# Sharing the post-norm scaling of the first two sublayers between the Vector engine and GpSimd

A Trainium2 kernel in raw Bass, reviewed for correctness before it was run.

## The reference

~~~python
import math
import jax
import jax.numpy as jnp
from jax import lax
import numpy as np
D_MODEL = 1024
BATCH = 1
SEQ = 256
DEPTH = 2
CTX_LEN = 256
GRID_W = 64
RMS_EPS = 1e-6
L2_EPS = 1e-6
ROPE_THETA = 10000.0
Q_BLOCK = 128
HEAD_DIM = 64
ATTN_SCALE = HEAD_DIM ** -0.5
DIFF_HEADS = 4
DIFF_V_DIM = 2 * HEAD_DIM
GQA_Q_HEADS = 8
GQA_KV_HEADS = 2
GQA_REP = GQA_Q_HEADS // GQA_KV_HEADS
DIFF_QK_W = DIFF_HEADS * 2 * HEAD_DIM
DIFF_V_W = DIFF_HEADS * DIFF_V_DIM
GQA_Q_W = GQA_Q_HEADS * HEAD_DIM
GQA_KV_W = GQA_KV_HEADS * HEAD_DIM
ATTN_SPLIT_IDX = (DIFF_QK_W, 2 * DIFF_QK_W, 2 * DIFF_QK_W + DIFF_V_W,
                  2 * DIFF_QK_W + DIFF_V_W + GQA_Q_W,
                  2 * DIFF_QK_W + DIFF_V_W + GQA_Q_W + GQA_KV_W)
ATTN_IN_W = 2 * DIFF_QK_W + DIFF_V_W + GQA_Q_W + 2 * GQA_KV_W
ATTN_OUT_W = DIFF_V_W + GQA_Q_W
GDN_HEADS = 8
GDN_HEAD_DIM = 128
GDN_W = GDN_HEADS * GDN_HEAD_DIM
GDN_CONV_K = 4
GDN_CONV_LEFT = 2
GDN_CHUNK = 64
GDN_IN_W = 4 * GDN_W + 4 * GDN_HEADS
FFN_HIDDEN = -(-8 * D_MODEL // (3 * 256)) * 256
kernel_name = "hybrid_diffgqa_gdeltanet_dit_prefix"
def rms_norm(x, g):
    xf = x.astype(jnp.float32)
    y = xf * lax.rsqrt(jnp.mean(xf * xf, axis=-1, keepdims=True) + RMS_EPS)
    return (y * g.astype(jnp.float32)).astype(x.dtype)
def l2_normalize(x):
    xf = x.astype(jnp.float32)
    return xf * lax.rsqrt(jnp.sum(xf * xf, axis=-1, keepdims=True) + L2_EPS)
def modulate(h, shift, scale):
    return h * (1.0 + scale) + shift
def axial_rope_tables(n_tokens, rows):
    row_ids = jnp.repeat(jnp.arange(rows, dtype=jnp.float32), GRID_W)[:n_tokens]
    col_ids = jnp.tile(jnp.arange(GRID_W, dtype=jnp.float32), rows)[:n_tokens]
    axis_dim = HEAD_DIM // 2
    inv_freq = ROPE_THETA ** (-jnp.arange(0, axis_dim, 2, dtype=jnp.float32) / axis_dim)
    ang_r = row_ids[:, None] * inv_freq
    ang_c = col_ids[:, None] * inv_freq
    ang = jnp.concatenate([ang_r, ang_r, ang_c, ang_c], axis=-1)
    return jnp.cos(ang), jnp.sin(ang)
def apply_axial_rope(x, cos, sin):
    shape = (1, cos.shape[0]) + (1,) * (x.ndim - 3) + (cos.shape[1],)
    cos = cos.reshape(shape).astype(x.dtype)
    sin = sin.reshape(shape).astype(x.dtype)
    x1, x2, x3, x4 = jnp.split(x, 4, axis=-1)
    rot = jnp.concatenate([-x2, x1, -x4, x3], axis=-1)
    return x * cos + rot * sin
def sweep_query_blocks(fn, *qs):
    B, L = qs[0].shape[:2]
    n_blk = L // Q_BLOCK
    blocks = tuple(jnp.swapaxes(q.reshape((B, n_blk, Q_BLOCK) + q.shape[2:]), 0, 1) for q in qs)
    out = lax.map(lambda blk: fn(*blk), blocks)
    return jnp.swapaxes(out, 0, 1).reshape((B, L) + out.shape[3:])
def attn_project(h, w_in, qk_g, rope):
    B, L, _ = h.shape
    p = h @ w_in
    dq, dk, dv, gq, gk, gv = jnp.split(p, ATTN_SPLIT_IDX, axis=-1)
    dq = dq.reshape(B, L, DIFF_HEADS, 2, HEAD_DIM)
    dk = dk.reshape(B, L, DIFF_HEADS, 2, HEAD_DIM)
    dv = dv.reshape(B, L, DIFF_HEADS, DIFF_V_DIM)
    gq = rms_norm(gq.reshape(B, L, GQA_KV_HEADS, GQA_REP, HEAD_DIM), qk_g[0])
    gk = rms_norm(gk.reshape(B, L, GQA_KV_HEADS, HEAD_DIM), qk_g[1])
    gv = gv.reshape(B, L, GQA_KV_HEADS, HEAD_DIM)
    if rope is not None:
        cos, sin = rope
        dq = apply_axial_rope(dq, cos, sin)
        dk = apply_axial_rope(dk, cos, sin)
        gq = apply_axial_rope(gq, cos, sin)
        gk = apply_axial_rope(gk, cos, sin)
    return dq, dk, dv, gq, gk, gv
def attend_heads(dq, gq, keys, lam, lam_init, subln_g):
    dk, dv, gk, gv = keys
    B, Q = dq.shape[:2]
    s = jnp.einsum('bqhmd,bthmd->bhmqt', dq, dk) * ATTN_SCALE
    p = jax.nn.softmax(s.astype(jnp.float32), axis=-1)
    a = (p[:, :, 0] - lam * p[:, :, 1]).astype(dv.dtype)
    d_out = jnp.einsum('bhqt,bthe->bqhe', a, dv)
    d_out = rms_norm(d_out, subln_g) * (1.0 - lam_init)
    s = jnp.einsum('bqgrd,btgd->bgrqt', gq, gk) * ATTN_SCALE
    p = jax.nn.softmax(s.astype(jnp.float32), axis=-1).astype(gv.dtype)
    g_out = jnp.einsum('bgrqt,btgd->bqgrd', p, gv)
    return jnp.concatenate([d_out.reshape(B, Q, DIFF_V_W), g_out.reshape(B, Q, GQA_Q_W)], axis=-1)
def even_mixer(h_lat, h_ctx, w_in, w_out, lam_vec, subln_g, qk_g, lam_init, rope, need_ctx):
    lv = lam_vec.astype(jnp.float32)
    lam = jnp.exp(jnp.sum(lv[0] * lv[1])) - jnp.exp(jnp.sum(lv[2] * lv[3])) + lam_init
    cq_d, ck_d, cv_d, cq_g, ck_g, cv_g = attn_project(h_ctx, w_in, qk_g, None)
    lq_d, lk_d, lv_d, lq_g, lk_g, lv_g = attn_project(h_lat, w_in, qk_g, rope)
    ctx_keys = (ck_d, cv_d, ck_g, cv_g)
    all_keys = tuple(jnp.concatenate([kc, kl], axis=1)
                     for kc, kl in zip(ctx_keys, (lk_d, lv_d, lk_g, lv_g)))
    o_lat = sweep_query_blocks(
        lambda dq, gq: attend_heads(dq, gq, all_keys, lam, lam_init, subln_g), lq_d, lq_g)
    y_lat = o_lat @ w_out
    y_ctx = None
    if need_ctx:
        y_ctx = attend_heads(cq_d, cq_g, ctx_keys, lam, lam_init, subln_g) @ w_out
    return y_lat, y_ctx
def short_conv(x, w):
    L = x.shape[1]
    xp = jnp.pad(x, ((0, 0), (GDN_CONV_LEFT, GDN_CONV_K - 1 - GDN_CONV_LEFT), (0, 0)))
    out = xp[:, 0:L] * w[0]
    for j in range(1, GDN_CONV_K):
        out = out + xp[:, j:j + L] * w[j]
    return out
def gdn_project(h, w_in, conv_w, a_log, dt_bias):
    B, L, _ = h.shape
    p = h @ w_in
    qkv, z, a, b = jnp.split(p, (3 * GDN_W, 4 * GDN_W, 4 * GDN_W + 2 * GDN_HEADS), axis=-1)
    qkv = jax.nn.silu(short_conv(qkv, conv_w))
    q, k, v = (t.reshape(B, L, GDN_HEADS, GDN_HEAD_DIM) for t in jnp.split(qkv, 3, axis=-1))
    q = l2_normalize(q) * (GDN_HEAD_DIM ** -0.5)
    k = l2_normalize(k)
    a = a.reshape(B, L, 2, GDN_HEADS).astype(jnp.float32)
    b = b.reshape(B, L, 2, GDN_HEADS).astype(jnp.float32)
    g = -jnp.exp(a_log.astype(jnp.float32)) * jax.nn.softplus(a + dt_bias.astype(jnp.float32))
    beta = jax.nn.sigmoid(b)
    return q, k, v, z.reshape(B, L, GDN_HEADS, GDN_HEAD_DIM), g, beta
def gated_delta_chunked(q, k, v, g, beta, state0):
    B, L, H, DK = q.shape
    DV = v.shape[-1]
    n = L // GDN_CHUNK
    f32 = jnp.float32
    def to_chunks(t):
        return jnp.transpose(t.astype(f32).reshape(B, n, GDN_CHUNK, H, t.shape[-1]), (1, 0, 3, 2, 4))
    qc, kc, vc = to_chunks(q), to_chunks(k), to_chunks(v)
    gc = jnp.transpose(g.astype(f32).reshape(B, n, GDN_CHUNK, H), (1, 0, 3, 2))
    bc = jnp.transpose(beta.astype(f32).reshape(B, n, GDN_CHUNK, H), (1, 0, 3, 2))
    gcum = jnp.cumsum(gc, axis=-1)
    tril = jnp.tril(jnp.ones((GDN_CHUNK, GDN_CHUNK), dtype=bool))
    strict = jnp.tril(jnp.ones((GDN_CHUNK, GDN_CHUNK), dtype=bool), -1)
    diff = gcum[..., :, None] - gcum[..., None, :]
    decay = jnp.where(tril, jnp.exp(jnp.where(tril, diff, 0.0)), 0.0)
    kb = kc * bc[..., None]
    vb = vc * bc[..., None]
    m = jnp.where(strict, jnp.einsum('nbhid,nbhjd->nbhij', kb, kc) * decay, 0.0)
    eye = jnp.eye(GDN_CHUNK, dtype=f32)
    tmat = lax.linalg.triangular_solve(eye + m, jnp.broadcast_to(eye, m.shape),
                                       left_side=True, lower=True, unit_diagonal=True)
    u = jnp.einsum('nbhij,nbhjd->nbhid', tmat, vb)
    w = jnp.einsum('nbhij,nbhjd->nbhid', tmat, kb * jnp.exp(gcum)[..., None])
    def step(S, xs):
        q_i, k_i, u_i, w_i, g_i, dec_i = xs
        attn = jnp.einsum('bhid,bhjd->bhij', q_i, k_i) * dec_i
        v_new = u_i - jnp.einsum('bhid,bhde->bhie', w_i, S)
        o = (jnp.einsum('bhid,bhde->bhie', q_i * jnp.exp(g_i)[..., None], S)
             + jnp.einsum('bhij,bhje->bhie', attn, v_new))
        g_last = g_i[..., -1]
        S = (S * jnp.exp(g_last)[..., None, None]
             + jnp.einsum('bhid,bhie->bhde', k_i * jnp.exp(g_last[..., None] - g_i)[..., None], v_new))
        return S, o
    S, o = lax.scan(step, state0.astype(f32), (qc, kc, u, w, gcum, decay))
    o = jnp.transpose(o, (1, 0, 3, 2, 4)).reshape(B, L, H, DV)
    return o.astype(v.dtype), S
def odd_mixer(h_lat, h_ctx, w_in, conv_w, a_log, dt_bias, norm_g, w_out, need_ctx):
    cq, ck, cv, cz, cg, cb = gdn_project(h_ctx, w_in, conv_w, a_log, dt_bias)
    lq, lk, lv, lz, lg, lb = gdn_project(h_lat, w_in, conv_w, a_log, dt_bias)
    B = h_lat.shape[0]
    s0 = jnp.zeros((B, GDN_HEADS, GDN_HEAD_DIM, GDN_HEAD_DIM), jnp.float32)
    flip = lambda t: jnp.flip(t, axis=1)
    o_cf, s_f = gated_delta_chunked(cq, ck, cv, cg[:, :, 0], cb[:, :, 0], s0)
    o_lf, _ = gated_delta_chunked(lq, lk, lv, lg[:, :, 0], lb[:, :, 0], s_f)
    o_cb, s_b = gated_delta_chunked(flip(cq), flip(ck), flip(cv), flip(cg[:, :, 1]), flip(cb[:, :, 1]), s0)
    o_lb, _ = gated_delta_chunked(flip(lq), flip(lk), flip(lv), flip(lg[:, :, 1]), flip(lb[:, :, 1]), s_b)
    def readout(o, z):
        o = rms_norm(o, norm_g) * jax.nn.silu(z)
        return o.reshape(o.shape[0], o.shape[1], GDN_W) @ w_out
    y_lat = readout(o_lf + flip(o_lb), lz)
    y_ctx = readout(o_cf + flip(o_cb), cz) if need_ctx else None
    return y_lat, y_ctx
def swiglu(h, w_gate_up, w_down):
    gate, up = jnp.split(h @ w_gate_up, 2, axis=-1)
    return (jax.nn.silu(gate) * up) @ w_down
def setup_inputs(seed: int = 0) -> dict:
    key = jax.random.key(seed)
    ks = jax.random.split(key, 20)
    f32 = jnp.float32
    n_even = (DEPTH + 1) // 2
    n_odd = DEPTH // 2
    def nrm(k, shape, scale):
        return jax.random.normal(k, shape, f32) * scale
    x = nrm(ks[0], (BATCH, SEQ, D_MODEL), 1.0)
    c = nrm(ks[1], (BATCH, D_MODEL), 1.0)
    ctx = nrm(ks[2], (BATCH, CTX_LEN, D_MODEL), 1.0)
    c_ctx = nrm(ks[3], (D_MODEL,), 1.0)
    ada_w = nrm(ks[4], (DEPTH, D_MODEL, 6 * D_MODEL), 0.5 * D_MODEL ** -0.5)
    ada_b = nrm(ks[5], (DEPTH, 6 * D_MODEL), 0.02)
    norm_g = 1.0 + nrm(ks[6], (DEPTH, 4, D_MODEL), 0.05)
    attn_w_in = nrm(ks[7], (n_even, D_MODEL, ATTN_IN_W), D_MODEL ** -0.5)
    attn_w_out = nrm(ks[8], (n_even, ATTN_OUT_W, D_MODEL), ATTN_OUT_W ** -0.5)
    diff_lambda = nrm(ks[9], (n_even, 4, HEAD_DIM), 0.1)
    diff_subln_g = 1.0 + nrm(ks[10], (n_even, DIFF_V_DIM), 0.05)
    gqa_qk_g = 1.0 + nrm(ks[11], (n_even, 2, HEAD_DIM), 0.05)
    gdn_w_in = nrm(ks[12], (n_odd, D_MODEL, GDN_IN_W), D_MODEL ** -0.5)
    gdn_conv_w = nrm(ks[13], (n_odd, GDN_CONV_K, 3 * GDN_W), GDN_CONV_K ** -0.5)
    gdn_a_log = jnp.log(jax.random.uniform(ks[14], (n_odd, 2, GDN_HEADS), f32, 1.0, 16.0))
    dt = jnp.exp(jax.random.uniform(ks[15], (n_odd, 2, GDN_HEADS), f32, math.log(1e-3), math.log(1e-1)))
    gdn_dt_bias = dt + jnp.log(-jnp.expm1(-dt))
    gdn_norm_g = 1.0 + nrm(ks[16], (n_odd, GDN_HEAD_DIM), 0.05)
    gdn_w_out = nrm(ks[17], (n_odd, GDN_W, D_MODEL), GDN_W ** -0.5)
    ffn_w_gate_up = nrm(ks[18], (DEPTH, D_MODEL, 2 * FFN_HIDDEN), D_MODEL ** -0.5)
    ffn_w_down = nrm(ks[19], (DEPTH, FFN_HIDDEN, D_MODEL), FFN_HIDDEN ** -0.5)
    return {"x": x, "c": c, "ctx": ctx, "c_ctx": c_ctx, "ada_w": ada_w, "ada_b": ada_b,
            "norm_g": norm_g, "attn_w_in": attn_w_in, "attn_w_out": attn_w_out,
            "diff_lambda": diff_lambda, "diff_subln_g": diff_subln_g, "gqa_qk_g": gqa_qk_g,
            "gdn_w_in": gdn_w_in, "gdn_conv_w": gdn_conv_w, "gdn_a_log": gdn_a_log,
            "gdn_dt_bias": gdn_dt_bias, "gdn_norm_g": gdn_norm_g, "gdn_w_out": gdn_w_out,
            "ffn_w_gate_up": ffn_w_gate_up, "ffn_w_down": ffn_w_down}
def reference(x, c, ctx, c_ctx, ada_w, ada_b, norm_g, attn_w_in, attn_w_out, diff_lambda,
              diff_subln_g, gqa_qk_g, gdn_w_in, gdn_conv_w, gdn_a_log, gdn_dt_bias, gdn_norm_g,
              gdn_w_out, ffn_w_gate_up, ffn_w_down):
    n_tokens = x.shape[1]
    rows = n_tokens // GRID_W
    rope = axial_rope_tables(n_tokens, rows)
    x_ctx = ctx
    silu_c = jax.nn.silu(c)
    silu_cc = jax.nn.silu(c_ctx)
    for l in range(DEPTH):
        need_ctx = l < DEPTH - 1
        i = l // 2
        mod_lat = (silu_c @ ada_w[l] + ada_b[l])[:, None, :]
        mod_ctx = silu_cc @ ada_w[l] + ada_b[l]
        sh1, sc1, gt1, sh2, sc2, gt2 = jnp.split(mod_lat, 6, axis=-1)
        csh1, csc1, cgt1, csh2, csc2, cgt2 = jnp.split(mod_ctx, 6, axis=-1)
        h_lat = modulate(rms_norm(x, norm_g[l, 0]), sh1, sc1)
        h_ctx = modulate(rms_norm(x_ctx, norm_g[l, 0]), csh1, csc1)
        if l % 2 == 0:
            lam_init = 0.8 - 0.6 * math.exp(-0.3 * l)
            y_lat, y_ctx = even_mixer(h_lat, h_ctx, attn_w_in[i], attn_w_out[i], diff_lambda[i],
                                      diff_subln_g[i], gqa_qk_g[i], lam_init, rope, need_ctx)
        else:
            y_lat, y_ctx = odd_mixer(h_lat, h_ctx, gdn_w_in[i], gdn_conv_w[i], gdn_a_log[i],
                                     gdn_dt_bias[i], gdn_norm_g[i], gdn_w_out[i], need_ctx)
        x = x + gt1 * rms_norm(y_lat, norm_g[l, 1])
        h = modulate(rms_norm(x, norm_g[l, 2]), sh2, sc2)
        x = x + gt2 * rms_norm(swiglu(h, ffn_w_gate_up[l], ffn_w_down[l]), norm_g[l, 3])
        if need_ctx:
            x_ctx = x_ctx + cgt1 * rms_norm(y_ctx, norm_g[l, 1])
            hc = modulate(rms_norm(x_ctx, norm_g[l, 2]), csh2, csc2)
            x_ctx = x_ctx + cgt2 * rms_norm(swiglu(hc, ffn_w_gate_up[l], ffn_w_down[l]), norm_g[l, 3])
    return x
_drawn_inputs = setup_inputs
def setup_inputs(seed=0):
    import zlib
    import numpy as np
    out = dict(_drawn_inputs(seed))
    spreads = {}
    factors = {'diff_lambda': 8.0, 'diff_subln_g': 3.35, 'gqa_qk_g': 8.0, 'gdn_norm_g': 3.917}
    for name, (base, spread) in spreads.items():
        noise = np.random.default_rng([zlib.crc32(name.encode()), seed]).standard_normal(out[name].shape)
        drawn = base * np.exp(spread * noise) if base else spread * noise
        out[name] = jnp.asarray(drawn.astype(out[name].dtype))
    for name, factor in factors.items():
        out[name] = (out[name] * factor).astype(out[name].dtype)
    return out
~~~

## The kernel before

This version passed the check below.

Parts that the change does not touch are left out, as marked.

~~~python
from contextlib import ExitStack
import numpy as np
import concourse.bass as bass
from concourse import mybir
F32 = mybir.dt.float32
F32R = mybir.dt.float32r
BF16 = mybir.dt.bfloat16
ALU = mybir.AluOpType
ACT = mybir.ActivationFunctionType
AXIS_X = mybir.AxisListType.X
P = 128
D = 1024
KT = D // P
CTX, LAT = 256, 256
T = CTX + LAT
STREAMS = ((0, CTX), (CTX, T))
GRID_W = 64
ROPE_THETA = 10000.0
RMS_EPS = 1e-6
L2_EPS = 1e-6
HEAD = 64
DIFF_HEADS = 4
GQA_HEADS = 8
GQA_KV = 2
DQ_COL, DK_COL, DV_COL, GQ_COL, GK_COL, GV_COL = 0, 512, 1024, 1536, 2048, 2176
LAM_INIT = 0.8 - 0.6 * 1.0
GDN_SCALE = 128 ** -0.5
FFN = 2816
FT = FFN // P
GH = 8
GW = GH * P
CHUNK = 128
BLOCK = 32
C_IDENT, C_ONES, C_TRIF, C_TRIB = 0, 128, 256, 384
C_HALF = 512
C_EPS = 514
C_ONE = 515
C_FOLD = 516
C_READ = 540
C_KEEP = 544
C_BLOCK, C_ROT, C_COS, C_SIN = 544, 672, 800, 1056
C_N = 1312
R_NORM, R_C, R_SUB, R_GDN, R_QKG, R_N = 0, 64, 80, 81, 82, 84
# ... lines 44 to 70 left out
ADA_WIDTH = 512
ADA_TILES = 2
ADA_STRIPS = 4
ADA_FIRST = 8
ADA_ROUNDS = KT // ADA_TILES
ADA_GROUPS = 6 * D // ADA_WIDTH
ADA_N = 2 * ADA_GROUPS * ADA_ROUNDS
ADA_BATCHES = ((0, 4), (4, 12), (12, 18), (18, 24))
ADA_MOST = max(b - a for a, b in ADA_BATCHES)
QKV_STEPS = ([("gk", 0), ("gv", 0)] + [("dk", t) for t in range(4)] + [("dv", t) for t in range(4)]
             + [("dq", t) for t in range(4)] + [("gq", t) for t in range(4)])
ATT_UNITS = [(tile, qb) for tile in range(KT) for qb in range(T // P)]
QK_TILES = [s for s in QKV_STEPS if s[0] not in ("gv", "dv")]
V_TILES = [s for s in QKV_STEPS if s[0] in ("gv", "dv")]
NORMED = [u for u, s in enumerate(QK_TILES) if s[0] in ("gk", "gq")]
GDN_STEPS = ([("ab", 0)] + [("k", h) for h in range(GH)] + [("v", h) for h in range(GH)]
             + [(kind, h) for h in range(GH) for kind in "qz"])
WHOLE_AT = 1 + 2 * GH
CONV_TILES = [s for s in GDN_STEPS if s[0] in "kvq"]
CONV_CHANNEL = {"q": 0, "k": GH, "v": 2 * GH}
DOWN_PARTS = ((0, 8), (8, 16), (16, FT))
# ... lines 92 to 103 left out
ADA_UNITS = [n for n in range(1, len(ATT_UNITS)) if n % 3][:20]
GAP_COUNTS = (2, 3, 6)
ADA_GAPS = {"gap0": 34 + 2 * len(ADA_UNITS), "gap1": 34 + 2 * len(ADA_UNITS) + sum(GAP_COUNTS)}
# ... lines 107 to 109 left out
def ada_after(phase, step):
    if phase == "start":
        return list(range(16))
    pair = lambda base, m: [base + 2 * m, base + 2 * m + 1]
    if phase == "qkv" and step % 2:
        return pair(16, step // 2)
    if phase == "att" and step in ADA_UNITS:
        return pair(34, ADA_UNITS.index(step))
    if phase in ADA_GAPS:
# ... lines 119 to 127 left out
def ada_turns(n):
    first, last = ada_edges(n)
    before = [ada_batch(n) - 1] if first and ada_batch(n) > 1 else []
    return before, [0] if last and ada_batch(n) == 0 else []
def stream():
    out = [("ada", n) for n in ada_after("start", 0)]
# ... lines 134 to 148 left out
def backbone(nc, x, c, ctx, c_ctx, ada_w, ada_b, norm_g, attn_w_in, attn_w_out, diff_lambda,
             diff_subln_g, gqa_qk_g, gdn_w_in, gdn_conv_w, gdn_a_log, gdn_dt_bias, gdn_norm_g,
             gdn_w_out, ffn_w_gate_up, ffn_w_down, tables, out):
    with ExitStack() as stack:
        def sem(name):
            return stack.enter_context(nc.semaphore(name))
# ... lines 155 to 162 left out
        N_RAW, N_SPLIT = 8, 3
        xT = place("xT", [KT, T])
        H_BASE = top[0]
        h_both = place("h_both", [2, KT, T], F32R)
        h_hi, h_lo = h_both[:, 0], h_both[:, 1]
        W_BASE = top[0]
# ... lines 169 to 171 left out
        W_HI_BASE = top[0]
        w_hi = [place(f"w_hi{n}", [KT, P], F32R) for n in range(N_SPLIT)]
        BIG = top[0]
# ... lines 175 to 190 left out
        TAIL = top[0] - (C_N - C_KEEP) * 4
        ada_rows = place("ada_rows", [ADA_WIDTH])
        lam_row = place("lam_row", [4 * HEAD])
        SILU_PAD = 2 * (ADA_MOST - 1)
# ... lines 195 to 256 left out
        pre_rstd, pre_sq, _ = norm_views("pre", BIG + 73728)
        post_views = [norm_views("post0", BIG + 73728), norm_views("post1", H_BASE + 16384),
                      norm_views("post2", BIG + 73728), norm_views("post3", H_BASE + 16384)]
        y_views = [at("y0", [KT, T], F32, BIG), at("y1", [KT, T], F32, H_BASE),
                   at("y2", [KT, T], F32, BIG), at("y3", [KT, T], F32, H_BASE)]
        out_sb = at("out_sb", [2, D], F32, BIG)
        banks = [stack.enter_context(nc.psum_tensor(f"bank{n}", [P, T], F32))[:] for n in range(8)]
        RINGS = {"work": (2, 3, 4, 5, 6), "side": (7, 1), "att": (2, 3, 4, 5, 6, 1), "out": (7,), "gdn": (2, 3, 4, 5), "extra": (0, 7, 1, 6), "core": (2, 3, 4, 5, 6, 7, 1, 0)}
# ... lines 265 to 274 left out
        silu_ready, ada_cleared = sem("silu_ready"), sem("ada_cleared")
        lam_sums, lam_exps, lam_ready = sem("lam_sums"), sem("lam_exps"), sem("lam_ready")
        rows_ready, mods_ready = sem("rows_ready"), sem("mods_ready")
        pre_sq_ready = sem("pre_sq_ready")
        pre_scaled, post_scaled = sem("pre_scaled"), sem("post_scaled")
        h32_ready, h_hi_ready, h_ready = sem("h32_ready"), sem("h_hi_ready"), sem("h_ready")
        y_acc_ready, x_updated = sem("y_acc_ready"), sem("x_updated")
        qk_normed, qk_cos, qk_roped, qk_out = sem("qk_normed"), sem("qk_cos"), sem("qk_roped"), sem("qk_out")
        max_ready, probs_ready, o_scaled = sem("max_ready"), sem("probs_ready"), sem("o_scaled")
        o_hi_ready, o_lo_ready = sem("o_hi_ready"), sem("o_lo_ready")
        act_hi_ready, act_lo_ready = sem("act_hi_ready"), sem("act_lo_ready")
        pads_ready = sem("pads_ready")
        conv_done = sem("conv_done")
        gate_pre, gate_exp, gate_sp = sem("gate_pre"), sem("gate_exp"), sem("gate_sp")
        h_whole_ready = sem("h_whole_ready")
        cum_ready, cum_turned, decays_ready = sem("cum_ready"), sem("cum_turned"), sem("decays_ready")
        decay_ready = sem("decay_ready")
        k_silu, v_silu, q_silu = sem("k_silu"), sem("v_silu"), sem("q_silu")
        blocks_in, blocks_masked = sem("blocks_in"), sem("blocks_masked")
        steps_done = sem("steps_done")
        key_sums_ready, key_norms, unit_gates = sem("key_sums_ready"), sem("key_norms"), sem("unit_gates")
        diagonals_in, inverse_in, turned_in = sem("diagonals_in"), sem("inverse_in"), sem("turned_in")
        diagonal_ready, turned_ready = sem("diagonal_ready"), sem("turned_ready")
        blocks_scaled = sem("blocks_scaled")
        cleared = sem("cleared")
        q_decayed, decay_masked = sem("q_decayed"), sem("decay_masked")
        v_end_ready, state_decayed = sem("v_end_ready"), sem("state_decayed")
        z_ready, q_squared = sem("z_ready"), sem("q_squared")
        read_sq, o_gated, o_whole_ready = sem("read_sq"), sem("o_gated"), sem("o_whole_ready")
        out_stored = sem("out_stored")
        half_out, silu_out, hidden_ready, y_taken = sem("half_out"), sem("silu_out"), sem("hidden_ready"), sem("y_taken")
        chunks = stream()
        if LAST_SUB < 2:
            chunks = [k for k in chunks if k[0] == "ada" or k[0] in ("qkv", "attout") or k[1] == 0]
        where = {key: n for n, key in enumerate(chunks)}
        split_chunks = [key for key in chunks if key[0] != "ada" and key[0] != "gdnout"
                        and not (key[0] == "gdn" and key[1] in "qz")]
        split_no = {key: n for n, key in enumerate(split_chunks)}
        def ahead(key, stop=None):
            last = len(split_chunks) - 1 if stop is None else split_no[stop]
            return min(split_no[key] + 2, last)
        LAST_DOWN = [("down", 0, KT - 1, 2), None]
        FIRST_CHUNK = [("qkv", "gk", 0), ("gate", 0, 0), ("gdn", "ab", 0), ("gate", 1, 0)]
        landed = []
        for n, key in enumerate(chunks):
            landed.append((landed[n - N_RAW] if n >= N_RAW else 0) + 16 * (2 if key[:2] == ("qkv", "gq") else 3 if key[0] == "attout" else 1))
        def raw_slot(key):
            return w_raw[where[key] % N_RAW]
        def wait_raw(eng, key):
            eng.wait_ge(raw_in[where[key] % N_RAW], landed[where[key]])
        def wait_product(eng, job):
            eng.wait_ge(products_done, done_at[job])
        def wait_evacuated(eng, job):
            bank, turn = turn_of[job]
            eng.wait_ge(evacuated[bank], turn)
        def release(ins, job):
            ins.then_inc(evacuated[turn_of[job][0]], 1)
        def bank(job):
            return banks[turn_of[job][0]]
        def chunk_shape(key):
            if key[0] == "down":
# ... lines 336 to 349 left out
        def split_out(split_to, i, m):
            if i == 0:
                split_to(ahead(("attout", m), ("attout", KT - 1)))
            elif m >= 5:
                split_to(split_no[FIRST_CHUNK[3]] + m - 5)
        def units(ap):
            return ap.rearrange("p (u n) -> p u n", n=P)
        CHUNKS = T // CHUNK
        LAT_CHUNK = CTX // CHUNK
        READS = GH // 2
        CONV_LEFT = 2
        INVERSE_AT = 27
        JOIN_AT = 30
        LAST_SPLIT = ("gdn", "v", GH - 1)
        LAST = len(GDN_STEPS)
        GROUPS = [(d, hq) for d in range(2) for hq in range(2)]
        E_BANKS = [(c, d, hq) for c in range(CHUNKS) for d, hq in GROUPS]
        E_AT = {5 + m: E_BANKS[4 * m:4 * m + 4] for m in range(4)}
        SOLVE_AT = {}
        for m in range(10):
            SOLVE_AT[17 + m] = [j for j in range(1, BLOCK - 1) if (j - 1) // 3 == m]
        VT_AT = {18 + m: [2 * m, 2 * m + 1] for m in range(GH // 2)}
        KT_AT = {22 + h: [h] for h in range(GH)}
        DIAGONAL_AT = {12: (0, 0), 13: (0, 1), 14: (1, 0), 15: (1, 1)}
        G_AT = {9: [(0, 0), (1, 0)], 10: [(2, 0), (3, 0)], 11: [(0, 1), (1, 1)], 12: [(2, 1), (3, 1)]}
# ... lines 375 to 379 left out
        def conv_step(n):
            return CONV_TILES.index(GDN_STEPS[n]) if 0 <= n < len(GDN_STEPS) and GDN_STEPS[n] in CONV_TILES else None
        def conv_lo(u):
            return CTX if CONV_TILES[u][0] == "q" else 0
# ... lines 384 to 437 left out
        def gdn_tensor(pe, take, finish, project, project_together, project_whole, to_tokens, turn_rows):
            def step(n):
                kind, h = GDN_STEPS[n]
                key = ("gdn", kind, h)
                if n == 0:
                    project_together(2, 0, [("gdn",) + GDN_STEPS[m] for m in range(2)], (chunk_shape(key)[1], P), "gdn")
                elif n >= WHOLE_AT:
                    project_whole(key)
                elif n > 1:
                    project(key, key, 0, "gdn")
            def pick(g, row):
# ... lines 449 to 467 left out
            FOUR = [(d, q) for q in range(2) for d in range(2)]
# ... lines 469 to 559 left out
            for job in core_jobs():
                kind = job[0]
                if kind == "T32" and job[1]:
                    join_halves(job[1], "core")
                elif kind == "Z64":
                    pe.wait_ge(diagonal_ready, 4)
                    pe.wait_ge(cleared, 1)
                    for d, q in FOUR:
                        wait_evacuated(pe, ("T32", d, job[1] // 2, q))
                    level_64("Z64", job[1])
                elif kind == "T64":
                    pe.wait_ge(turned_ready, 1)
                    for d in range(2):
                        wait_evacuated(pe, ("Z64", d, job[1]))
                    level_64("T64", job[1])
                elif kind == "RL":
                    c, d, hq = job[1:]
                    dst = take(job, "core")
# ... lines 578 to 581 left out
                    finish(m, job)
                elif kind == "KQ":
                    c, hq = job[1:]
                    pe.wait_ge(q_silu, GH)
# ... lines 586 to 590 left out
                    finish(m, job)
                elif kind in ("KS", "VN", "S", "O"):
                    s, d, hq = job[1:]
                    c = scan_chunk(d, s)
                    if kind == "KS":
                        wait_evacuated(pe, ("S", s - 1, d, hq))
                    elif kind == "VN" and s:
                        wait_evacuated(pe, ("KS", s, d, hq))
                    elif kind == "VN":
                        wait_evacuated(pe, ("vt", GH - 1))
                    elif kind == "S":
                        if s < LAT_CHUNK:
                            wait_evacuated(pe, ("VN", s, d, hq))
# ... lines 604 to 616 left out
                    for i in range(4):
                        part, h = dst[:, i * P:(i + 1) * P], 4 * hq + i
                        slot = d * GH + h
                        if kind == "KS":
                            m = nc.tensor.matmul(part, k_fm[:, h, tokens(c)], state[:, slot, :], start=True, stop=True)
                        elif kind == "VN":
                            m = nc.tensor.matmul(part, gram[d][:, c * GH + h, :],
                                                 scan_rhs[:, slot, :] if s else v_tok[:, h, c, :], start=True, stop=True)
                        elif kind == "S":
                            m = nc.tensor.matmul(part, k_tok[:, c, h, :], v_end[:, slot, :], start=True, stop=True)
                        else:
# ... lines 628 to 630 left out
                    finish(m, job)
                elif kind == "read":
                    pair = job[1]
                    dst = take(job, "core")
# ... lines 635 to 673 left out
        def gdn_scalar(act, link, split_to, rstd, preload_logs):
            act.wait_ge(pads_ready, 1)
            for n in range(LAST + 1):
                if n < LAST:
# ... lines 678 to 682 left out
                    if kind == "ab":
                        release(nc.scalar.activation(ab_fm[0:4 * GH, :], bank(key)[0:4 * GH, :], ACT.Copy), key)
                    elif kind == "z":
                        if h == GH - 2:
                            act.wait_ge(steps_done, 1)
# ... lines 688 to 699 left out
                u = conv_step(n - 1)
                if u is not None and CONV_TILES[u][0] != "k":
                    act.wait_ge(conv_done, u + 1)
                    nc.scalar.activation(conv_dst(u), conv_dst(u), ACT.Silu).then_inc(
# ... lines 704 to 755 left out
            for job in core_jobs():
                kind = job[0]
                if kind == "Z64":
                    c = job[1]
                    for d in range(2):
                        part = slice(64 * d, 64 * d + 64)
                        wait_product(act, ("Z64", d, c))
                        release(nc.scalar.activation(z64[part, c * GH:(c + 1) * GH, :],
                                                     bank(("Z64", d, c))[part, :].rearrange("p (u n) -> p u n", n=64),
                                                     ACT.Copy), ("Z64", d, c))
                elif kind == "RL":
                    c, d, hq = job[1:]
                    wait_product(act, job)
# ... lines 769 to 1045 left out
        decayed_at = {key: n + 1 for n, key in enumerate(decayed_list)}
        def gdn_gpsimd(pool, link):
            pool.wait_ge(x_updated, 2 * KT)
            for n in range(2):
                nc.gpsimd.memset(conv_in[n][:, :, 0:2], 0.0)
                last = nc.gpsimd.memset(conv_in[n][:, :, CTX + 2:CTX + 3], 0.0)
            last.then_inc(pads_ready, 1)
            def clear_32():
                for d in range(2):
                    for q in range(2):
                        wait_product(pool, ("Z32", d, 1, q))
                    for q in range(2):
                        a, b = (2 * q, 2 * q + 1) if d else (2 * q + 1, 2 * q)
# ... lines 1059 to 1061 left out
                last.then_inc(cleared, 1)
                pool.wait_ge(cleared, 1)
            def clear_64(c):
                units_of = slice(c * GH, (c + 1) * GH)
                for d in range(2):
                    wait_product(pool, ("Z64", d, c))
                    part, cols = (slice(0, 64), slice(64, P)) if d else (slice(64, P), slice(0, 64))
                    last = nc.gpsimd.memset(gram[d][part, units_of, cols], 0.0)
                    if d == 0:
                        link(last)
                last.then_inc(cleared, 1)
                pool.wait_ge(cleared, 2 + c)
            def decay_queries(d):
                for hq in range(2):
                    for c in range(LAT_CHUNK, CHUNKS):
                        wait_evacuated(pool, ("RL", c, d, hq))
                    nc.gpsimd.tensor_tensor(q_dec[d][hq], q_dec[d][hq], q_fm[:, 4 * hq:4 * hq + 4, :],
                                            ALU.mult).then_inc(q_decayed, 1)
# ... lines 1080 to 1088 left out
            for c in range(LAT_CHUNK, CHUNKS):
                for hq in range(2):
                    wait_evacuated(pool, ("G", c, hq))
                mask_decays(c)
            pool.wait_ge(blocks_in, 1)
            link(nc.gpsimd.affine_select(blocks, blocks, [[0, 2], [1, BLOCK], [-1, BLOCK]], ALU.is_gt, 0.0, base=0,
                                         channel_multiplier=0))
# ... lines 1096 to 1102 left out
            for s, d, hq in decayed_list:
                c = scan_chunk(d, s)
                slots = slice(d * GH + 4 * hq, d * GH + 4 * hq + 4)
                wait_evacuated(pool, ("S", s - 1, d, hq))
                wait_product(pool, ("O" if s == LAT_CHUNK else "KS", s, d, hq))
                by = el[:, c, slots].unsqueeze(2).to_broadcast([P, 4, P])
                nc.gpsimd.tensor_tensor(state[:, slots, :], state[:, slots, :], by, ALU.mult).then_inc(state_decayed, 1)
        block = stack.enter_context(nc.Block())
        @block.tensor
        def _(pe):
# ... lines 1113 to 1239 left out
            def pre_norm(i):
# ... lines 1241 to 1247 left out
                done_at[("pre", i)] = jobs[0]
            def post_norm(i):
                lo = first_out(i)
                pe.wait_ge(y_acc_ready, (i + 1) * KT)
                dst = take(("post", i), "side")
                finish(nc.tensor.matmul(dst[:, lo:T], ones, post_views[i][2][:, lo:T],
                                        start=True, stop=True), ("post", i))
            def attention_out():
                pe.wait_ge(o_hi_ready, KT)
# ... lines 1257 to 1307 left out
            for n in range(len(QKV_STEPS) + 2):
                if n < len(QKV_STEPS):
                    key = ("qkv",) + QKV_STEPS[n]
                    if n == 0:
                        project_together(0, 0, [("qkv",) + step for step in QKV_STEPS[0:2]])
                    elif n > 1:
                        project(key, key, 0)
                    ada(ada_after("qkv", n))
                if 0 < n <= len(QKV_STEPS) and QKV_STEPS[n - 1] in V_TILES:
                    step = QKV_STEPS[n - 1]
                    wait_evacuated(pe, ("qkv",) + step)
# ... lines 1319 to 1386 left out
            ada(ada_after("gap0", 0))
            post_norm(0)
            ada(ada_after("gap0", 1))
            pre_norm(1)
            ada(ada_after("gap0", 2))
            ffn(0)
            ada(ada_after("gap1", 0))
            post_norm(1)
            if LAST_SUB == 3:
                ada(ada_after("gap1", 1))
# ... lines 1397 to 1399 left out
                project_gdn_out()
                post_norm(2)
                pre_norm(3)
                ffn(1)
                post_norm(3)
            for half in range(2):
                for t in range(LAT // P):
# ... lines 1407 to 1413 left out
        def _(act):
# ... lines 1415 to 1465 left out
            def take_y(i, m):
# ... lines 1467 to 1475 left out
                if m == 0:
                    act.wait_ge(mods_ready, i // 2 * 4 + (4 if i % 2 else 2))
                nc.scalar.activation(post_views[i][1][:, m % 2, lo:T], src[:, lo:T], ACT.Square)
                for s in range(lo // CTX, 2):
                    a, b = STREAMS[s]
                    last = nc.scalar.activation(y_views[i][:, m, a:b], src[:, a:b], ACT.Copy,
                                                scale=mod_col(i // 2, 3 * (i % 2) + 2, m, s))
                if i == 3:
                    last.then_inc(y_taken, 1)
                else:
                    release(last, ("y", i, m))
            def post_norm(i):
                lo = first_out(i)
                rstd(post_views[i][0][:, lo:T], bank(("post", i))[:, lo:T], ("post", i), 1.0 / D)
            def out_project(i, name):
                for m in range(KT):
                    split_out(split_to, i, m)
                    take_y(i, m)
            def ffn(layer):
                i = 2 * layer + 1
                lo = first_token(i)
                for n in range(2 * FT):
# ... lines 1498 to 1500 left out
                    if layer:
                        wait_product(act, key)
                        if n >= 4 and n % 2 == 0:
                            act.wait_ge(hidden_ready, n // 2 - 1)
                        nc.scalar.activation((a_tmp if n % 2 else s_tmp)[:, j % 2, 0:LAT], bank(key)[:, LAT:2 * LAT],
                                             ACT.Copy).then_inc(half_out, 1)
                        if n % 2:
# ... lines 1508 to 1511 left out
                            nc.scalar.activation(act_hi[:, n // 2, lo:T], a_tmp[:, j % 2, lo:T],
                                                 ACT.Copy).then_inc(act_hi_ready, 1)
                    elif n % 2 == 0:
                        wait_product(act, key)
                        if n >= 4:
# ... lines 1517 to 1573 left out
            for n in range(len(ATT_UNITS) + TURN_LAG + 2):
                if n == SPLIT_OUT_AT:
                    split_to(ahead(("attout", 0)))
                if n < len(ATT_UNITS):
                    tile, qb = ATT_UNITS[n]
                    for m in range(2):
# ... lines 1580 to 1583 left out
                        release(nc.scalar.activation(probs[:, n % PROB_RING, m, 0:keys_of(qb)],
                                                     bank(("s", n, m))[:, 0:keys_of(qb)], ACT.Exp,
                                                     bias=stats[:, n % 4, m:m + 1],
                                                     accum_out=stats[:, n % 4, 2 + m:3 + m]), ("s", n, m))
                if TURN_LAG < n <= len(ATT_UNITS) + TURN_LAG and ATT_UNITS[n - TURN_LAG - 1][1] == 3:
                    tile = ATT_UNITS[n - TURN_LAG - 1][0]
                    src = bank(("o", tile))
# ... lines 1591 to 1611 left out
            out_project(0, "attout")
            post_norm(0)
            pre_norm(1)
            ffn(0)
            post_norm(1)
            if LAST_SUB == 3:
                pre_norm(2)
                gdn_scalar(act, link, split_to, rstd, preload_logs)
                out_project(2, "gdnout")
                post_norm(2)
                pre_norm(3)
                ffn(1)
                post_norm(3)
        @block.vector
        def _(dve):
# ... lines 1627 to 1676 left out
            def pre_norm(i):
                lo = first_token(i)
                split_to(split_no[FIRST_CHUNK[i]] + 1)
                wait_evacuated(dve, ("pre", i))
                for k in range(KT + AHEAD):
                    if k < KT and i:
                        scale_x(i, k)
                    if k >= AHEAD:
                        m = k - AHEAD
                        dve.wait_ge(h_hi_ready, i * KT + m + 1)
                        nc.vector.tensor_tensor(h_lo[:, m, lo:T], h_work[:, m, lo:T],
                                                h_hi[:, m, lo:T].bitcast(F32), ALU.subtract).then_inc(h_ready, 1)
                        if m == KT - 4:
                            split_to(ahead(FIRST_CHUNK[i]))
            def sum_y(i, m):
                lo = first_out(i)
                acc, sq = post_views[i][2][:, lo:T], post_views[i][1][:, m % 2, lo:T]
                if i == 3:
                    dve.wait_ge(half_out, 2 * FT + m + 1)
                    release(nc.vector.tensor_tensor(lat_sums[:, m % 2, CTX:T], bank(("y", i, m))[:, 0:LAT],
                                                    lat_sums[:, m % 2, 0:LAT], ALU.add), ("y", i, m))
                    dve.wait_ge(y_taken, m + 1)
                else:
                    wait_evacuated(dve, ("y", i, m))
                if m == 0:
                    nc.vector.tensor_copy(acc, sq).then_inc(y_acc_ready, 1)
                else:
                    dve.wait_ge(y_acc_ready, i * KT + m)
                    nc.vector.tensor_tensor(acc, acc, sq, ALU.add).then_inc(y_acc_ready, 1)
            def post_norm(i):
                lo = first_out(i)
                wait_evacuated(dve, ("post", i))
                for k in range(KT + 1):
                    if k < KT:
                        nc.vector.tensor_tensor(y_views[i][:, k, lo:T], y_views[i][:, k, lo:T],
                                                post_views[i][0][:, lo:T], ALU.mult).then_inc(post_scaled, 1)
                    if k:
                        dve.wait_ge(post_scaled, i * KT + k)
                        nc.vector.tensor_tensor(xT[:, k - 1, lo:T], y_views[i][:, k - 1, lo:T], xT[:, k - 1, lo:T],
                                                ALU.add).then_inc(x_updated, 1)
            def ffn(layer):
                i = 2 * layer + 1
                lo = first_token(i)
                for n in range(2 * FT):
                    split_to(ahead(("gate", layer, n)))
                    j = layer * FT + n // 2
                    key = ("gate", layer, n)
                    if layer:
                        dve.wait_ge(half_out, n + 1)
                        part = (a_tmp if n % 2 else s_tmp)[:, j % 2, 0:LAT]
                        release(nc.vector.tensor_tensor(part, bank(key)[:, 0:LAT], part, ALU.add), key)
                        if n % 2:
                            wait_evacuated(dve, key)
                            if n >= 5:
                                dve.wait_ge(act_lo_ready, j - 1)
                            dve.wait_ge(silu_out, n // 2 + 1)
                            nc.vector.tensor_tensor(a_tmp[:, j % 2, lo:T], part, s_tmp[:, j % 2, lo:T],
                                                    ALU.mult).then_inc(hidden_ready, 1)
                    elif n % 2:
                        wait_product(dve, key)
                        wait_evacuated(dve, ("gate", layer, n - 1))
                        if n >= 5:
                            dve.wait_ge(act_lo_ready, j - 1)
                        release(nc.vector.tensor_tensor(a_tmp[:, j % 2, lo:T], bank(key)[:, lo:T],
                                                        s_tmp[:, j % 2, lo:T], ALU.mult), key)
                    ada(ada_after(f"gate{layer}", n))
                for m in range(KT):
                    split_to(ahead(("down", layer, m, 2), LAST_DOWN[layer]))
# ... lines 1745 to 1767 left out
            for n in range(len(QKV_STEPS) + 2):
                if n < len(QKV_STEPS):
                    kind, t = QKV_STEPS[n]
                    split_to(ahead(("qkv", kind, t), LAST_QKV))
                    ada(ada_after("qkv", n))
                if 0 < n <= len(QKV_STEPS) and QKV_STEPS[n - 1] in V_TILES:
                    kind, t = QKV_STEPS[n - 1]
                    job = ("v_turned", kind, t)
# ... lines 1776 to 1820 left out
            for n in range(len(ATT_UNITS) + TURN_LAG + 2):
# ... lines 1822 to 1826 left out
                if n == SPLIT_OUT_AT:
                    split_to(ahead(("attout", 0)))
                if TURN_LAG < n <= len(ATT_UNITS) + TURN_LAG and ATT_UNITS[n - TURN_LAG - 1][1] == 3:
                    tile = ATT_UNITS[n - TURN_LAG - 1][0]
                    if tile >= DIFF_HEADS:
# ... lines 1832 to 1840 left out
            for m in range(KT):
                split_out(split_to, 0, m)
                sum_y(0, m)
            post_norm(0)
            pre_norm(1)
            ffn(0)
            post_norm(1)
            if LAST_SUB == 3:
                pre_norm(2)
                ada([ADA_N - 1])
                gdn_vector(dve, link, split_to, take_mods)
                for m in range(KT):
                    split_out(split_to, 2, m)
                    sum_y(2, m)
                post_norm(2)
                pre_norm(3)
                ffn(1)
                post_norm(3)
            for half in range(2):
                for t in range(LAT // P):
                    job = ("out", t, half)
                    wait_product(dve, job)
                    release(nc.vector.tensor_copy(out_sb[:, t, half * 512:(half + 1) * 512], bank(job)), job)
        @block.gpsimd
        def _(pool):
            chain = [0]
            def link(ins):
                chain[0] += 1
                ins.then_inc(pool_chain, 1)
                pool.wait_ge(pool_chain, chain[0])
            def ffn(layer):
                lo = first_token(2 * layer + 1)
                for n in range(2 * FT):
                    if n % 2:
                        j = layer * FT + n // 2
                        pool.wait_ge(act_hi_ready, j + 1)
                        nc.gpsimd.tensor_tensor(act_lo[:, n // 2, lo:T], a_tmp[:, j % 2, lo:T],
                                                act_hi[:, n // 2, lo:T].bitcast(F32),
                                                ALU.subtract).then_inc(act_lo_ready, 1)
            def split_o(tile, src, lo):
                nc.gpsimd.tensor_tensor(h_lo[:, tile, lo:T], src, h_hi[:, tile, lo:T].bitcast(F32),
                                        ALU.subtract).then_inc(o_lo_ready, 1)
            for n in range(len(QKV_STEPS) + 2):
                for u in rotate_at(n):
                    if u in NORMED:
                        pool.wait_ge(qk_normed, NORMED.index(u) + 1)
                    else:
                        wait_evacuated(pool, ("qkv",) + QK_TILES[u])
                    if u >= 2:
                        pool.wait_ge(qk_roped, u - 1)
                    nc.gpsimd.tensor_tensor(qk_cosed[:, u % 2, :], qk_n[:, u % 3, CTX:T], cosT,
                                            ALU.mult).then_inc(qk_cos, 1)
                    pool.wait_ge(qk_roped, u + 1)
                    if u < 5:
                        last = nc.gpsimd.tensor_copy(k_sb[:, u, :], qk_n[:, u % 3, :])
                    else:
                        last = nc.gpsimd.tensor_scalar(q_sb[:, u - 5, :], qk_n[:, u % 3, :], HEAD ** -0.5, None,
                                                       ALU.mult)
                    last.then_inc(qk_out, 1)
            for tile in range(KT):
                pool.wait_ge(o_hi_ready, tile + 1)
                split_o(tile, o_sb[:, tile, :], 0)
            ffn(0)
            if LAST_SUB == 3:
                gdn_gpsimd(pool, link)
                ffn(1)
        @block.sync
        def _(sp):
            def columns(w, lo, width=P):
                return w[:, lo:lo + width].rearrange("(k p) m -> p k m", p=P)
            def source(key):
                kind = key[0]
                if kind == "ada":
                    layer, n = divmod(key[1], ADA_GROUPS * ADA_ROUNDS)
                    group, part = divmod(n, ADA_ROUNDS)
                    rows = slice(part * ADA_TILES * P, (part + 1) * ADA_TILES * P)
                    return columns(ada_w[layer][rows, :], group * ADA_WIDTH, ADA_WIDTH)
                if kind == "qkv":
                    col = {"gk": GK_COL, "gv": GV_COL, "dk": DK_COL, "dv": DV_COL, "dq": DQ_COL}
                    return columns(attn_w_in[0], col[key[1]] + key[2] * P)
                if kind == "gate":
                    j, up = divmod(key[2], 2)
                    return columns(ffn_w_gate_up[key[1]], up * FFN + j * P)
                if kind == "down":
                    a, b = DOWN_PARTS[key[3]]
                    return columns(ffn_w_down[key[1]][a * P:b * P, :], key[2] * P)
                if kind == "gdn":
                    col = {"q": 0, "k": GW, "v": 2 * GW, "z": 3 * GW, "ab": 4 * GW}[key[1]]
                    return columns(gdn_w_in[0], col + key[2] * P, chunk_shape(key)[1])
                return columns(gdn_w_out[0], key[1] * P)
            vec = lambda a, n: a.rearrange("(r p) -> r p", p=P)
            sp.dma_start(tab, tables).then_inc(tables_in, 16)
            sp.dma_start(tok[:, 0:2, :], ctx[0].rearrange("(t p) d -> p t d", p=P)).then_inc(tok_in, 16)
            sp.dma_start(tok[:, 2:4, :], x[0].rearrange("(t p) d -> p t d", p=P)).then_inc(tok_in, 16)
            for n, key in enumerate(chunks):
# ... lines 1936 to 1938 left out
                if key[0] == "gdnout":
                    if n % N_RAW == Z_SLOT:
                        wait_product(sp, ("T32", 1, 1, 1))
                    elif n % N_RAW in (TURNED_SLOT, TURNED_SLOT + 1, Z64_SLOT, Z64_SLOT + 1):
                        wait_product(sp, ("T64", 1, CHUNKS - 1))
                    elif n % N_RAW in (Q_DEC_SLOT, Q_DEC_SLOT + 1):
                        wait_product(sp, ("O", CHUNKS - 1, 1, 1))
                slot, done = w_raw[n % N_RAW], raw_in[n % N_RAW]
                if key[:2] == ("qkv", "gq"):
                    for g in range(GQA_KV):
                        col = GQ_COL + g * (GQA_HEADS // GQA_KV) * HEAD + key[2] * HEAD
                        sp.dma_start(slot[:, :, g * HEAD:(g + 1) * HEAD],
                                     columns(attn_w_in[0], col, HEAD)).then_inc(done, 16)
                elif key[0] == "attout":
                    rest = attn_w_out[0][DIFF_HEADS * P:, key[1] * P:(key[1] + 1) * P]
                    sp.dma_start(slot[:, 0:DIFF_HEADS, :],
# ... lines 1955 to 1968 left out
ROW_DMAS = 12
TURNED_SLOT, Z64_SLOT, Q_DEC_SLOT, Z_SLOT = 0, 2, 5, 7
LAST_SUB = 3
AHEAD = 3
LAST_QKV = ("qkv",) + QKV_STEPS[-1]
SPLIT_OUT_AT = len(ATT_UNITS)
TURN_LAG, PROB_RING = 3, 4
SUBLN_AT = [4 * h + 5 + TURN_LAG for h in range(DIFF_HEADS)]
# ... lines 1977 to 1980 left out
_INS = ['x', 'c', 'ctx', 'c_ctx', 'ada_w', 'ada_b', 'norm_g', 'attn_w_in', 'attn_w_out', 'diff_lambda',
        'diff_subln_g', 'gqa_qk_g', 'gdn_w_in', 'gdn_conv_w', 'gdn_a_log', 'gdn_dt_bias', 'gdn_norm_g',
        'gdn_w_out', 'ffn_w_gate_up', 'ffn_w_down']
def kernel(**inputs):
# ... lines 1985 to 1991 left out
    for name, a in given + [("tables", shape_tables())]:
        arrays[f"in_{name}"] = a
        args.append(nc.dram_tensor(f"in_{name}", a.shape, _mybir.dt.from_np(a.dtype), kind="ExternalInput").ap())
    args.append(nc.dram_tensor("out_0", (1, LAT, D), F32, kind="ExternalOutput").ap())
# ... lines 1996 to 1999 left out
~~~

## The change

After each sublayer, `post_norm` multiplies the eight tiles of y by the reciprocal RMS and adds them to the residual `xT`, all on the Vector engine. For the first two sublayers, where both streams are live, the change gives the multiplications of the odd tiles to GpSimd, which is free at that point. A new semaphore, `pool_scaled`, tells the Vector engine when an odd tile is ready. The thresholds on `post_scaled` are renumbered for the halved count, and the last two sublayers keep the old path.

~~~diff
--- before.py
+++ after.py
@@ -301,8 +301,9 @@
         v_end_ready, state_decayed = sem("v_end_ready"), sem("state_decayed")
         z_ready, q_squared = sem("z_ready"), sem("q_squared")
         read_sq, o_gated, o_whole_ready = sem("read_sq"), sem("o_gated"), sem("o_whole_ready")
         out_stored = sem("out_stored")
+        pool_scaled = sem("pool_scaled")
         half_out, silu_out, hidden_ready, y_taken = sem("half_out"), sem("silu_out"), sem("hidden_ready"), sem("y_taken")
         chunks = stream()
         if LAST_SUB < 2:
             chunks = [k for k in chunks if k[0] == "ada" or k[0] in ("qkv", "attout") or k[1] == 0]
@@ -1706,13 +1707,16 @@
             def post_norm(i):
                 lo = first_out(i)
                 wait_evacuated(dve, ("post", i))
                 for k in range(KT + 1):
-                    if k < KT:
+                    pooled = i < 2
+                    if k < KT and not (pooled and k % 2):
                         nc.vector.tensor_tensor(y_views[i][:, k, lo:T], y_views[i][:, k, lo:T],
                                                 post_views[i][0][:, lo:T], ALU.mult).then_inc(post_scaled, 1)
-                    if k:
-                        dve.wait_ge(post_scaled, i * KT + k)
+                    if k and pooled and k % 2 == 0:
+                        dve.wait_ge(pool_scaled, (i * KT + k) // 2)
+                    elif k:
+                        dve.wait_ge(post_scaled, (i * KT + k + 1) // 2 if pooled else (i - 2) * KT + KT + k)
                         nc.vector.tensor_tensor(xT[:, k - 1, lo:T], y_views[i][:, k - 1, lo:T], xT[:, k - 1, lo:T],
                                                 ALU.add).then_inc(x_updated, 1)
             def ffn(layer):
                 i = 2 * layer + 1
@@ -1876,8 +1880,13 @@
                         pool.wait_ge(act_hi_ready, j + 1)
                         nc.gpsimd.tensor_tensor(act_lo[:, n // 2, lo:T], a_tmp[:, j % 2, lo:T],
                                                 act_hi[:, n // 2, lo:T].bitcast(F32),
                                                 ALU.subtract).then_inc(act_lo_ready, 1)
+            def post_norm(i):
+                wait_evacuated(pool, ("post", i))
+                for k in range(1, KT, 2):
+                    nc.gpsimd.tensor_tensor(y_views[i][:, k, :], y_views[i][:, k, :], post_views[i][0],
+                                            ALU.mult).then_inc(pool_scaled, 1)
             def split_o(tile, src, lo):
                 nc.gpsimd.tensor_tensor(h_lo[:, tile, lo:T], src, h_hi[:, tile, lo:T].bitcast(F32),
                                         ALU.subtract).then_inc(o_lo_ready, 1)
             for n in range(len(QKV_STEPS) + 2):
@@ -1899,9 +1908,11 @@
                     last.then_inc(qk_out, 1)
             for tile in range(KT):
                 pool.wait_ge(o_hi_ready, tile + 1)
                 split_o(tile, o_sb[:, tile, :], 0)
+            post_norm(0)
             ffn(0)
+            post_norm(1)
             if LAST_SUB == 3:
                 gdn_gpsimd(pool, link)
                 ffn(1)
         @block.sync
~~~

## The check

The check is the build for the chip, then a run in the instruction-level simulator with its race detector on. The run must end, and the outputs must be finite and agree with the reference within bounds. The ways it can end:

A. it passes
B. a data race: two accesses to the same memory (SBUF, PSUM or DRAM) that nothing orders, a PSUM bank conflict among them
C. a semaphore race: a wait that different increments can meet, or an increment or clear that is not ordered with a wait and can change what the wait sees
D. deadlock or hang: instructions wait on each other for ever, whether the build finds the cycle, the simulator stops, or the run times out
E. NaN or inf turns up in an output or on the way
F. wrong values: finite, but they differ from the reference by more than the check allows
G. a read of memory that was never written or still holds another tile's data, or an access out of bounds
H. the build refuses the kernel: no space, an operand or instruction that the hardware rules do not allow, or a check of the builder such as low-precision accumulation
I. the chip stops the program with an error

## The review, before the run

**Control flow of the Vector `post_norm` (least trusted).** Before the change, one `if k:` held both the wait and the residual add. It is now two branches:

`if k and pooled and k % 2 == 0: dve.wait_ge(pool_scaled, ...)`
`elif k: dve.wait_ge(post_scaled, ...)`

The add into `xT[:, k - 1, lo:T]`, with its `.then_inc(x_updated, 1)`, keeps the indentation of the `elif` body. It therefore runs only on the `elif` path.

Trips for i = 0, k = 0 to 8:
- k = 0: multiply tile 0; no add.
- k = 1, 3, 5, 7: wait for `post_scaled` 1, 2, 3, 4, then add tiles 0, 2, 4, 6.
- k = 2, 4, 6: multiply tile k, wait for `pool_scaled` 1, 2, 3; no add.
- k = 8: wait for `pool_scaled` 4; no add.

Tiles 1, 3, 5 and 7 are scaled by GpSimd and never added. `x_updated` rises by 4 per pooled call instead of 8, so it stands at 4 after `post_norm(0)` and could reach only 8 after `post_norm(1)`.

**Consumers of `x_updated`.** The visible one is `pool.wait_ge(x_updated, 2 * KT)` in `gdn_gpsimd`, which needs 16. The missing 8 could come only from `post_norm(2)`. That runs after `gdn_scalar`, whose first line is `act.wait_ge(pads_ready, 1)`, and `pads_ready` is raised by GpSimd after that same wait. This is a cycle.

The stop should come earlier. `pre_norm(1)` must see all eight updated tiles before its sum of squares, and its waits, in lines left out, were sized for 8. With 4 increments the squares stall. PE then never finishes `("pre", 1)`, the Vector engine stands at `wait_evacuated(dve, ("pre", i))`, and GpSimd stands in `ffn(0)` at `act_hi_ready`. The Trainium skill, "Debugging Trainium Hangs", lists unsatisfiable semaphore waits as a cause of kernel hangs.

**Could something else fail first?**
- Wrong values: tiles without their residual would be wrong, but the run does not reach an output.
- Race on `xT`: the odd tiles are not written in `post_norm(0)`. If a consumer reads tile k at `x_updated >= k + 1`, tile 2 was added at count 2 and tile 4 at count 3, so an early read finds finished data.
- GpSimd reading y and rstd: `wait_evacuated(pool, ("post", i))` follows the ACT rstd. That follows the PE product, which waited for `y_acc_ready`, and that followed each evacuated y. The chain is ordered.
- Vector against GpSimd on `y_views`: even and odd tiles are disjoint, and `post_views[i][0]` is only read by both.
- Reuse of `BIG + 73728`: `pre_rstd` and the `post0` views share this base. The new rstd needs the complete pre-norm sum, which is not reached. With the adds present, the wait at k = 8 would cover GpSimd's reads.
- Consecutive GpSimd multiplies touch different tiles on the same partitions, so they need no link.

**Counts otherwise.**
- `post_scaled`: `(i * KT + k + 1) // 2` gives 1 to 4 for i = 0 and 5 to 8 for i = 1, matching tiles 0, 2, 4, 6.
- For i = 2 and 3 the threshold is `(i - 2) * KT + KT + k`, so 9 to 16 and 17 to 24, on top of 8 earlier increments. Correct.
- `pool_scaled`: 1 to 4, then 5 to 8, all from GpSimd in order. No second producer, no clear.

**Legality.** The GpSimd operands are fp32 SBUF tiles, so the PSUM ban in the Trainium skill, "GPSIMD Engine Reference", is not touched. Using full T matches `lo:T` if `first_out` is 0 for the first two sublayers, as context is still live there. One extra semaphore should fit. No uninitialised bytes are read.

The arithmetic of the new thresholds is right; the branch that swallowed four adds per call is not.

Chances: A 2%, B 2%, C 1%, D 92%, E 0%, F 2%, G 0%, H 1%, I 0%.

Forecast: D.

## The result

The version deadlocked.

~~~text
DeadlockException: Deadlock detected!
simulate(): machine quiescent with 64 timeline(s) still parked — deadlock:
  core 0 I-10161: parked on SemWait { wait: SyncWait { sync_type: semaphore, id: 117, ant_name: Some("w_hi_ready"), wait_mode: sem_ge_imm, wait_value: Some(27), wait_reg: None }, receive_overhead_ns: 7 }
  core 0 I-10163: parked on DeviceAcquire { device: Engine { engine: DVE, component: WAIT_STAGE }, role: OTHER, parts: DeviceParts { mask: 65535, mode: 0 } }
  core 0 I-10165: parked on DeviceAcquire { device: Engine { engine: DVE, component: WAIT_STAGE }, role: OTHER, parts: DeviceParts { mask: 65535, mode: 0 } }
  core 0 I-10166: parked on DeviceAcquire { device: Engine { engine: DVE, component: WAIT_STAGE }, role: OTHER, parts: DeviceParts { mask: 65535, mode: 0 } }
  core 0 I-10167: parked on DeviceAcquire { device: Engine { engine: DVE, component: WAIT_STAGE }, role: OTHER, parts: DeviceParts { mask: 65535, mode: 0 } }
  core 0 I-10168: parked on DeviceAcquire { device: Engine { engine: DVE, component: WAIT_STAGE }, role: OTHER, parts: DeviceParts { mask: 65535, mode: 0 } }
  core 0 I-10170: parked on DeviceAcquire { device: Engine { engine: DVE, component: WAIT_STAGE }, role: OTHER, parts: DeviceParts { mask: 65535, mode: 0 } }
  core 0 I-10171: parked on DeviceAcquire { device: Engine { engine: DVE, component: WAIT_STAGE }, role: OTHER, parts: DeviceParts { mask: 65535, mode: 0 } }
  core 0 I-10173: parked on DeviceAcquire { device: Engine { engine: DVE, component: WAIT_STAGE }, role: OTHER, parts: DeviceParts { mask: 65535, mode: 0 } }
  core 0 I-10179: parked on DeviceAcquire { device: Engine { engine: DVE, component: ISSUE_QUEUE }, role: OTHER, parts: DeviceParts { mask: 65535, mode: 0 } }
  core 0 I-11628: parked on SemWait { wait: SyncWait { sync_type: semaphore, id: 149, ant_name: Some("act_hi_ready"), wait_mode: sem_ge_imm, wait_value: Some(1), wait_reg: None }, receive_overhead_ns: 35 }
  core 0 I-11630: parked on DeviceAcquire { device: Engine { engine: Pool, component: WAIT_STAGE }, role: OTHER, parts: DeviceParts { mask: 65535, mode: 0 } }
  core 0 I-11632: parked on DeviceAcquire { device: Engine { engine: Pool, component: WAIT_STAGE }, role: OTHER, parts: DeviceParts { mask: 65535, mode: 0 } }
  core 0 I-11634: parked on DeviceAcquire { device: Engine { engine: Pool, component: WAIT_STAGE }, role: OTHER, parts: DeviceParts { mask: 65535, mode: 0 } }
  core 0 I-11636: parked on DeviceAcquire { device: Engine { engine: Pool, component: WAIT_STAGE }, rol
~~~

## The repair

A later version passed the same check. Against the failing version:

~~~diff
--- before.py
+++ after.py
@@ -1710,18 +1710,19 @@
                 for k in range(KT + 1):
                     pooled = i < 2
                     if k < KT and not (pooled and k % 2):
                         nc.vector.tensor_tensor(y_views[i][:, k, lo:T], y_views[i][:, k, lo:T],
                                                 post_views[i][0][:, lo:T], ALU.mult).then_inc(post_scaled, 1)
                     if k and pooled and k % 2 == 0:
                         dve.wait_ge(pool_scaled, (i * KT + k) // 2)
                     elif k:
                         dve.wait_ge(post_scaled, (i * KT + k + 1) // 2 if pooled else (i - 2) * KT + KT + k)
+                    if k:
                         nc.vector.tensor_tensor(xT[:, k - 1, lo:T], y_views[i][:, k - 1, lo:T], xT[:, k - 1, lo:T],
                                                 ALU.add).then_inc(x_updated, 1)
             def ffn(layer):
                 i = 2 * layer + 1
                 lo = first_token(i)
                 for n in range(2 * FT):
                     split_to(ahead(("gate", layer, n)))
                     j = layer * FT + n // 2
                     key = ("gate", layer, n)
~~~

## Why

**The fault.** It lies in which of the new branches holds the body:

`if k and pooled and k % 2 == 0: dve.wait_ge(pool_scaled, (i * KT + k) // 2)`
`elif k:`

Before the change, a single `if k:` held both the wait and the residual add into `xT`. Now the add, with its `.then_inc(x_updated, 1)`, sits in the `elif` body only. When `pooled` is true and k is 2, 4, 6 or 8, the Vector engine waits for GpSimd and then does nothing. Tiles 1, 3, 5 and 7 are scaled but never added. `x_updated` gains 4 in `post_norm(0)` where it used to gain 8.

**How the message comes about.** GpSimd is parked at `act_hi_ready` 1, the first wait of `ffn(0)`, so it has left `post_norm(0)`. That means `("post", 0)` was evacuated, so every `sum_y(0, m)` had already run on the Vector engine.

The waits in the Vector engine's `post_norm(0)` can all be met: `post_scaled` to 4 by its own multiplies, `pool_scaled` to 4 by GpSimd. Next in its order is `pre_norm(1)`, whose first statement after `lo` is set is `split_to(split_no[FIRST_CHUNK[i]] + 1)`, with `("gate", 0, 0)` as `FIRST_CHUNK[1]`.

The 18 QKV steps and the 8 attention-output chunks make 26 split chunks. If the stream puts those first and `w_hi_ready` rises once per chunk, `("gate", 0, 0)` is the 27th. The message shows the Vector engine parked on `w_hi_ready` 27.

The Vector engine therefore needs the high half of that weight chunk from another engine. The fitting explanation is that ScalarE, the likely producer, is in its own `pre_norm(1)`, waiting for an `x_updated` value above 4 before it reaches that split. The later increments in the printed code come from the Vector engine's `post_norm(1)` and the calls after it, which stand behind the parked wait. GpSimd waits in turn for an activation that needs the gate product.

**The repair.** The one added line, `if k:`, puts the add back under its own condition after either wait. All eight tiles are added, `x_updated` rises by 8 per call, and the sums are right again. Each odd tile's add still follows its `pool_scaled` wait. This is a cure: the missing work is restored, and no threshold was lowered. The `pool_scaled` semaphore, the renumbered `post_scaled` waits and GpSimd's `post_norm` stand unchanged in the passing version, so they were not the fault.

**Not settled.** The list of parked instructions is cut off before any ScalarE or TensorE entry. The ScalarE `pre_norm` and the bodies of `split_to` are left out above. So the exact wait on `x_updated`, and the engine that raises `w_hi_ready`, are inferred.

## On a chip

Yes: a semaphore that receives 4 increments per call, where the printed wait for `2 * KT` after two calls needs 8 from each, stays short on a chip too, and the kernel would hang until the runtime's timeout. This rests on the code and on the Trainium skill, "Debugging Trainium Hangs", which names unsatisfiable semaphore waits as a cause of hangs; no chip run is shown.

## The review in hindsight

The review was right, and the step that decided it was the trip table for i = 0. It wrote down which values of k reach the add and found "no add" at 2, 4, 6 and 8. Counting `x_updated` then gave 4 in place of 8. The forecast that GpSimd would stand in `ffn(0)` at `act_hi_ready` matches the message.

One step was off. The review said that "the Vector engine stands at `wait_evacuated(dve, ("pre", i))`". In `pre_norm`, the line just above it is `split_to(split_no[FIRST_CHUNK[i]] + 1)`, and the parked wait on `w_hi_ready` 27 fits a stop inside that call. The review took the first visible wait for the first wait and skipped the call in front of it. Reading the function from its top, and counting 18 + 8 earlier split chunks, would have pointed to that call, and to the value if `w_hi_ready` rises once per chunk.

## What to carry to other kernels

When one wait is split into two alternatives, check that the work which followed the wait still runs after both. Write out, for each trip, which branch is taken and which increments it makes, then compare the total with what the old loop produced. To predict where an engine parks, read its code in order from the last wait known to be met, helper calls included. The semaphore named in a deadlock message may be a link or more away from the one that is short.
